# A change to a kernel

A Trainium2 kernel in raw Bass. Each change is traced through the code before it is run; then its result is given, and at the end why.

## The inputs

From the reference program:

~~~python
D_MODEL = 1024
BATCH = 1
SEQ = 256
DEPTH = 2
N_HEADS = 8
N_KV_HEADS = 2
HEAD_DIM = 64
ATTN_WIDTH = N_HEADS * HEAD_DIM
KV_WIDTH = N_KV_HEADS * HEAD_DIM
WINDOW = 128
ROT_DIM = HEAD_DIM // 4
ROPE_THETA = 500000.0
HGRN_HEADS = 4
HGRN_HEAD_DIM = 128
HGRN_WIDTH = HGRN_HEADS * HGRN_HEAD_DIM
CHUNK = 64
NORM_EPS = 1e-6
MASK_VALUE = -1e30
SPLITS = (ATTN_WIDTH, KV_WIDTH, KV_WIDTH, ATTN_WIDTH,
          HGRN_WIDTH, HGRN_WIDTH, HGRN_WIDTH, HGRN_WIDTH,
          D_MODEL, D_MODEL)
IN_WIDTH = 2 * ATTN_WIDTH + 2 * KV_WIDTH + 4 * HGRN_WIDTH + 2 * D_MODEL
DEPTH_2 = 1
N_ATT_HEADS = 8
ATT_WIDTH = N_ATT_HEADS * HEAD_DIM
Q_BLOCK = 128
CONV_WIDTH = 512
CONV_K = 3
N_GROUPS = 4
EXPERTS_PER_GROUP = 4
N_EXPERTS = N_GROUPS * EXPERTS_PER_GROUP
TOP_K_IN_GROUP = 2
D_EXPERT = 256
PLE_DIM = 256
EPS = 1e-6
NEG_INF = -1e30
PROJ_SIZES = (ATT_WIDTH, ATT_WIDTH, ATT_WIDTH, N_ATT_HEADS,
              CONV_WIDTH, CONV_WIDTH, CONV_WIDTH, D_MODEL, D_MODEL)
def setup_inputs(seed=0):
    out = dict(first_inputs(seed))
    for name, value in second_inputs(seed + 1).items():
        if name != "x":
            out[name + "_2"] = value
    return out
def setup_inputs(seed=0):
    import zlib
    import numpy as np
    out = dict(_drawn_inputs(seed))
    spreads = {}
    factors = {'attn_sinks': 8.0,
     'lb_logits': 6.515,
     'q_norm_g_2': 3.968,
     'k_norm_g_2': 4.785,
     'b_rg_2': 3.176,
     'b_re_2': 21.435,
     'ple_norm_g_2': 6.364}
    for name, (base, spread) in spreads.items():
        noise = np.random.default_rng([zlib.crc32(name.encode()), seed]).standard_normal(out[name].shape)
        drawn = base * np.exp(spread * noise) if base else spread * noise
        out[name] = __import__('jax').numpy.asarray(drawn.astype(out[name].dtype))
    for name, factor in factors.items():
        out[name] = (out[name] * factor).astype(out[name].dtype)
    return out
~~~

## The kernel

This version passes the check below. Parts that the changes do not touch are left out, as marked.

~~~python
from contextlib import ExitStack
import numpy as np
import concourse.bass as bass
from concourse import mybir
F32 = mybir.dt.float32
F32R = mybir.dt.float32r
I32 = mybir.dt.int32
U8 = mybir.dt.uint8
U32 = mybir.dt.uint32
ALU = mybir.AluOpType
ACT = mybir.ActivationFunctionType
AX = mybir.AxisListType.X
P = 128
TT = 2
D = 1024
HEAD = 64
KT = D // P
W = 512
RING = 3
# ... lines 20 to 44 left out
TM = T2 + NT2
EXPERTS = 16
STEPS = 16
# ... lines 48 to 54 left out
EXPERT_TILES = step_tiles()
AT_TILE = {key: TM + 1 + i for i, key in enumerate(EXPERT_TILES)}
TG = TM + 1 + len(EXPERT_TILES)
# ... lines 58 to 63 left out
def half(s):
# ... lines 65 to 68 left out
assert all(len(windows(s)) == 2 or BANKS[s] not in (BANKS[s - 1], BANKS[s + 1] if s + 1 < STEPS else None)
# ... lines 70 to 77 stand in the diff
LAST_PIECES = [(0, 0, W), (1, 0, W // 2), (1, W // 2, W)]
# ... lines 79 to 85 left out
def raw_slot(t):
    return t % RING if t < TM + RING else t - TM if t < TM + RAWS else raw_slot(t - RAWS)
# ... lines 88 to 97 left out
def loads_of(t):
    return sum(raw_slot(u) == raw_slot(t) for u in range(t + 1))
# ... lines 100 to 109 left out
        self.base = base
# ... lines 111 to 113 left out
    def turn(self, name, layer=0):
        i = self.names.index(name)
        pair = (self.first + i) % 2
        return pair, layer * self.per[pair] + self.base[pair] + i // 2 + 1
# ... lines 118 to 120 left out
    at, out = first, {}
# ... lines 122 to 127 left out
AUX2 = Turns(JOBS2, [AUX1.base[p] + 2 * AUX1.per[p] for p in range(2)], 1)
# ... lines 129 to 141 left out
def build(nc, A, out):
    ctx = ExitStack()
    with ctx:
# ... lines 145 to 148 left out
        raw = sb("raw", [P, RING, 2048])
# ... lines 150 to 153 left out
        hT_hi = sb("hT_hi", [P, KT, TT * P], F32R)
# ... lines 155 to 160 stand in the diff
        ga = sb("ga", [P, KT, TT * P])
# ... lines 162 to 180 left out
        ident = sb("ident", [P, P])
# ... lines 182 to 193 left out
        ones = sb("ones", [P, P])
# ... lines 195 to 205 left out
        bias = sb("bias", [P, 28])
# ... lines 207 to 210 left out
        def late(name, shape, dt=F32, at=None):
            size = 4
            for n in shape[1:]:
                size *= n
            where = place[0] if at is None else at
            if at is None:
                place[0] += size
                assert place[0] <= arena_end
            return nc.alloc_sbuf_tensor_at("sb_" + name, shape, dt, offset=where)
        wf_hi, wf_lo = (late(f"wf_{n}", [P, KT, P], F32R, at=s_ring_at + i * 4 * KT * P) for i, n in enumerate(("hi", "lo")))
# ... lines 221 to 226 stand in the diff
        sil = late("sil", [P, 2, 2, 256])
        hid = late("hid", [P, 2, 2, 256])
        y_hi = [None, late("y1_hi", [P, D], F32R, at=pair_at)]
        y_lo = [None, late("y1_lo", [P, D], F32R, at=pair_at + 4 * D)]
        pick = late("pick", [P, TT, 256], F32R)
        pick_T = late("pick_T", [P, 2, 256], F32R)
        iota1 = late("iota1", [P, 256])
# ... lines 234 to 261 left out
        tri = sc128[:, 0:256]
# ... lines 263 to 268 left out
        wf_twice = wf[:, :, :].unsqueeze(2).broadcast_to([P, KT, 2, 8])
# ... lines 270 to 276 stand in the diff
        x_hi, x_lo = (t[:, :].rearrange("p (t k q) -> p t k q", t=TT, k=KT) for t in (w_hi3, w_lo3))
        def quarter(t, k):
            return t.rearrange("p (m k n) -> p k m n", m=2, k=4)[:, k]
        def part(first, *shape):
            n = 1
            for m in shape:
                n *= m
            out = small[:, first:first + n]
            if len(shape) == 2:
                return out.rearrange("p (a b) -> p a b", a=shape[0])
# ... lines 287 to 306 stand in the diff
        hid_half = [xm[:, 256 * i:256 * (i + 1)] for i in range(2)]
        low_factors = late("low_factors", [P, 24])[:, 0:17]
        all_ids = late("all_ids", [P, 256]).rearrange("p (j k n) -> p j k n", j=4, k=4)
        slot_id, group_id = part(764, 2), part(766, 4)
        not_below = part(774, 4, 4)
        def shifts_of(t):
            base = t[:, 0, 1:2]
            return bass.AP(tensor=base.tensor, offset=base.offset, ap=[list(base.ap[0]), [8, TT], [1, 4], [1, 4]])
        mm = [ctx.enter_context(nc.psum_tensor(f"mm{i}", [P, 1024], F32)) for i in range(2)]
        aux = [ctx.enter_context(nc.psum_tensor(f"aux{i}", [P, 1024], F32)) for i in range(2)]
# ... lines 317 to 322 left out
        def other_rows(w):
            return own_rows(1 - w)
# ... lines 325 to 331 left out
        raw_loaded = [sem(f"raw_loaded{i}") for i in range(RAWS)]
# ... lines 333 to 341 left out
        names = ("ident_ready", "iota_ready", "amask_ready", "cols_ready", "setup_pe", "lb_in", "lb_exp",
# ... lines 343 to 350 left out
                 "pT_lo_ready", "x_part", "wr_ready", "logits_T_ready", "logits_ready", "xT_ready", "x_hi_ready", "x_lo_ready", "router_ready", "shift_ready", "exp_ready", "use_ready", "use_counted",
                 "ffn_gain_in", "iota_done", "consts_ready", "ghot_ready", "rank_ready", "total_ready", "order_ready", "pick_ready", "slot_diag_ready",
# ... lines 353 to 359 stand in the diff
        def tile_width(tile):
# ... lines 361 to 370 left out
        def load_rows(engine, some, loaded):
            for name, src in some:
                a = COL_AT[name]
                dst = colrows[a:a + COL_COUNT[name], :]
                if src.shape[1] < P:
                    dst = dst.rearrange("r (two c) -> r two c", two=2)
                    src = src.unsqueeze(1).broadcast_to([1, 2, HEAD])
# ... lines 378 to 384 left out
        def _(sp):
            def load(t, halves, sofar):
                sp.wait_ge(lo_split, sofar + 1)
                sp.sem_inc(S["load_begun"], 1)
# ... lines 389 to 440 left out
            src = A["w_ple_2"].rearrange("(k p) n -> p k n", p=P)
            dst = raws[raw_slot(TM)].rearrange("p (k n) -> p k n", n=D)
            load_late(TM, [(dst[:, k], src[:, k]) for k in range(2)])
            sp.wait_ge(S["order_ready"], 1)
            expert = []
            for key in EXPERT_TILES:
                kind, s = key
                t = AT_TILE[key]
                if kind == "up0":
                    if s == 1:
                        sp.wait_ge(S["order_ready"], 2)
                    expert.append(sp.value_load(order_i[0:1, column(s):column(s) + 1], min_val=0, max_val=EXPERTS - 1))
                part = {"up0": 0, "up1": 1, "down": "down"}[kind]
                pieces = expert_halves(t, expert[s], part)
                if t == TM + 1:
                    sp.wait_ge(lo_split, RING + raw_before(t) + 1)
# ... lines 457 to 464 stand in the diff
                load_late(TG + i, halves(TG + i, tile))
            for i, (tt, a, b) in enumerate(OUT_PIECES):
                sp.wait_ge(S["final_ready"], i + 1)
                sp.dma_start(out[tt * P:(tt + 1) * P, a:b], x[:, tt, a:b]).then_inc(S["out_done"], 16)
            sp.wait_ge(S["out_done"], 16 * len(OUT_PIECES))
        @block.gpsimd
        def _(pool):
            angle_count = [0]
            def step(ins):
                angle_count[0] += 1
                ins.then_inc(S["angle_chain"], 1)
                pool.wait_ge(S["angle_chain"], angle_count[0])
# ... lines 477 to 511 left out
            for b in (1, 3):
                i = pool.affine_select(out=amask[:, b, :], in_=amask[:, b, :], compare_op=ALU.is_ge, fill=MASKED,
                                       base=0, pattern=[[-1, P]], channel_multiplier=1)
# ... lines 515 to 525 left out
            pool.memset(selneg, 0.0).then_inc(S["pool_chain"], 1)
            pool.memset(tri, 1.0).then_inc(S["pool_chain"], 1)
            pool.wait_ge(S["pool_chain"], 4)
            sel3 = selneg.rearrange("h (g c) -> h g c", g=8)
            pool.affine_select(out=sel3, in_=sel3, compare_op=ALU.not_equal, fill=-1.0, base=0,
                               pattern=[[-1, 8], [0, P]], channel_multiplier=1).then_inc(S["pool_chain"], 1)
            pool.wait_ge(S["pool_chain"], 5)
            pool.affine_select(out=sel3, in_=sel3, compare_op=ALU.not_equal, fill=-1.0, base=-64,
# ... lines 534 to 539 stand in the diff
            pool.iota(counted[:, 280:344], pattern=[[1, 4], [4, 4], [1, 4]], base=1, channel_multiplier=0).then_inc(S["pool_chain"], 1)
            pool.wait_ge(S["pool_chain"], 6)
            pool.tensor_copy(next_ids.rearrange("p k n -> p (k n)"), counted[:, 280:344]).then_inc(S["pool_chain"], 1)
            pool.wait_ge(S["pool_chain"], 7)
# ... lines 544 to 552 left out
            pool.wait_ge(S["x_hi_ready"], 2)
# ... lines 554 to 560 stand in the diff
                                   ).then_inc(S["quarter_ready"], 1)
        @block.tensor
        def _(pe):
            pe.sem_inc(tile_done, RING)
            for p in range(2):
                pe.sem_inc(mm_free[p], 1)
                pe.sem_inc(aux_free[p], 1)
# ... lines 568 to 704 left out
            def pv(turn, u, n, vpart, shared):
                pe.wait_ge(S["pT_ready"], n * 3 + (u + 1))
                ps = begin(turn)
# ... lines 708 to 718 left out
                else:
                    for c in range(2):
                        for kt in range(2):
                            for odd in range(2):
                                i = 2 * c + odd
                                last = pe.matmul(ps[64 * odd:64 * odd + 64, c * P:(c + 1) * P], vpart(unit_heads(u)[i], kt),
                                                 p_of[:, 2 * i + kt, :], start=kt == 0, stop=kt == 1, skip_group_check=True)
                end(turn, last)
            def keep_busy(times):
                for i in range(times):
                    pe.matmul(aux[0][:, W:W + P], ident[:], ident[:], start=True, stop=True)
            pe.wait_ge(S["ident_ready"], 1)
            keep_busy(4)
            pe.wait_ge(in_norm_w, 16)
            pe.transpose(mm[1][:, 0:2 * KT], colrows[0:2 * KT, :], ident[0:2 * KT, 0:2 * KT]).then_inc(S["setup_pe"], 1)
            keep_busy(2)
            pe.wait_ge(in_x[0], 16)
            begin((1, 1))
            for k in range(4):
                for tt in range(TT):
                    last = pe.transpose(aux[1][:, k * 256 + tt * P:k * 256 + (tt + 1) * P], x[:, tt, k * P:(k + 1) * P], ident[:])
                if k == 1:
                    last.then_inc(S["x_half_T"], 1)
            end((1, 1), last)
            keep_busy(2)
            for L in range(2):
                def job(name):
                    return AUX1.turn(name, L)
                def level(j):
                    name = f"L{j}"
                    pe.wait_ge(S["W_ready"], level_count(j, L))
                    ps = begin(job(name))
# ... lines 751 to 926 left out
            def late_transposes():
                ps = begin(job("R1"))
# ... lines 929 to 936 left out
            def ranks():
                pe.wait_ge(S["ghot_ready"], 1)
                ps = aux[1]
# ... lines 940 to 953 stand in the diff
                pe.wait_ge(S["use_ready"], 2)
                ps = aux[0]
                pe.matmul(ps[:, W:W + 8], tri[:, 0:P], used_hot.rearrange("p t g -> p (t g)"), start=True, stop=False,
                          skip_group_check=True)
# ... lines 958 to 966 left out
            pe.wait_ge(lo_split, TM + RING + 1)
# ... lines 968 to 976 left out
            uses()
# ... lines 978 to 983 stand in the diff
            pe.wait_ge(S["x_lo_ready"], 3)
            for h in range(2):
# ... lines 986 to 1006 left out
            def up(s, part):
# ... lines 1008 to 1028 left out
                for k in range(4):
# ... lines 1030 to 1035 left out
                    for w in windows(s):
# ... lines 1037 to 1040 left out
                        last = pe.matmul(dst, a_lo, q[0][:, k], start=False, stop=part == 1 and k == 3,
                                         skip_group_check=True)
                last.then_inc(tile_done, 1)
            def hidden_T(s):
                pe.wait_ge(S["hid_ready"], s + 1)
                if s >= 1:
                    pe.wait_ge(S["eT_lo_ready"], s)
                for k in range(2):
                    for w in windows(s):
                        last = pe.transpose(aux[1][:, W + k * 256 + w * P:W + k * 256 + (w + 1) * P],
                                            hid_of(s, w)[:, k * P:(k + 1) * P], ident[:])
                last.then_inc(S["eT_ready"], 1)
            def down(s):
                t = AT_TILE["down", s]
                pe.wait_ge(lo_split, nth_split(t) + RING + 1)
                pe.wait_ge(S["eT_lo_ready"], s + 1)
# ... lines 1057 to 1063 stand in the diff
                            last = products(mm[w][:, c * W:(c + 1) * W], lhs, k, w,
                                            [q[:, k, c * W:(c + 1) * W] for q in parts],
                                            s == 0 and k == 0, s == LAST_STEP[w] and k == 1)
                        if s == STEPS - 1 and c == 0:
                            last.then_inc(S["y_half"], 1)
                last.then_inc(tile_done, 1)
            for s in range(STEPS):
# ... lines 1071 to 1079 stand in the diff
            down(STEPS - 2)
            down(STEPS - 1)
            def scatter(w, c):
                bank = aux[0] if c == 0 else mm[0]
                pe.wait_ge(S["y_lo_ready"], 2 if w == 0 else 3 + c)
                for tt in range(TT):
                    for i, y in enumerate((y_hi[w], y_lo[w])):
                        last = pe.matmul(bank[:, tt * W:(tt + 1) * W], pick_T[:, w, tt * P:(tt + 1) * P],
                                         y[:, c * W:(c + 1) * W], start=w == 0 and i == 0, stop=w == 1 and i == 1,
                                         skip_group_check=True)
# ... lines 1090 to 1129 left out
        def _(act):
# ... lines 1131 to 1135 left out
            def link(ins):
                chain[0] += 1
                ins.then_inc(S["act_chain"], 1)
                act.wait_ge(S["act_chain"], chain[0])
# ... lines 1140 to 1419 left out
            def hi_late(t):
                act.wait_ge(raw_loaded[raw_slot(t)], 32 * loads_of(t))
                if split_before(t) is not None:
                    act.wait_ge(tile_done, RING + split_before(t) + 1)
                else:
                    act.wait_ge(S["gather_ready"], 4)
                act.activation(his[split_slot(t)], raws[raw_slot(t)], ACT.Copy).then_inc(hi_split, 1)
# ... lines 1427 to 1465 left out
            def high_quarter(t, k):
                ins = act.activation(quarter(his[split_slot(t)], k), quarter(raws[raw_slot(t)], k), ACT.Copy)
                ins.then_inc(S["quarter_hi"] if k < 3 else hi_split, 1)
# ... lines 1469 to 1473 left out
            gathered_high(0)
# ... lines 1475 to 1485 stand in the diff
            gathered_high(3)
            act.wait_ge(raw_loaded[raw_slot(TM + 2)], 32 * loads_of(TM + 2))
            act.wait_ge(tile_done, RING + split_before(TM + 2) + 1)
# ... lines 1489 to 1491 left out
            def silu(s):
                act.wait_ge(tile_done, RING + AT_TILE["up1", s] + 1)
                if whole(s):
                    w = half(s)
                    act.activation(sil[own_rows(w), s % 2, w, :], bank_of(s, w)[other_rows(w), 0:256], ACT.Silu,
                                   scale=low_factors[other_rows(w), 16:17]).then_inc(S["sil_ready"], 1)
                    return
                for w in windows(s):
                    ins = act.activation(sil[:, s % 2, w, :], bank_of(s, w)[:, 0:256], ACT.Silu, scale=slots[:, w, 16:17])
# ... lines 1501 to 1512 stand in the diff
                if w == 0:
                    act.wait_ge(tile_done, RING + AT_TILE["down", LAST_STEP[0]] + 1)
                act.activation(y_hi[w][:, cs], mm[w][:, cs], ACT.Copy).then_inc(S["y_hi_ready"], 1)
            def hi_until(s, done):
# ... lines 1517 to 1519 left out
            done = hi_until(0, 2)
            act.wait_ge(S["slots_taken"], 1)
            silu(0)
            for s in range(1, STEPS):
# ... lines 1524 to 1539 stand in the diff
                    act.wait_ge(S["tail_T_ready"], kk // 2 + 1)
                act.activation(hT_hi[:, kk, :], tail_T(kk), ACT.Copy, scale=gains_of("ple_norm")[:, kk:kk + 1]
                               ).then_inc(hT_hi_ready, 1)
            hi_late(TG + 3)
# ... lines 1544 to 1547 left out
            act.wait_ge(tile_done, TG + (RING + 2))
            for tt in range(TT):
                act.activation(pg[:, tt, 0:W], aux[0][:, tt * W:(tt + 1) * W], ACT.Sigmoid, scale=r[:, tt:tt + 1]
                               ).then_inc(S["pg_ready"], 1)
# ... lines 1552 to 1559 left out
        def _(dve):
            chain = [0]
            def link(ins):
                chain[0] += 1
                ins.then_inc(S["dve_chain"], 1)
                dve.wait_ge(S["dve_chain"], chain[0])
# ... lines 1566 to 1570 left out
            def tt_(out_, a, b, op):
                return dve.tensor_tensor(out_, a, b, op)
            def ts_(out_, a, s1, op0, s2=None, op1=None):
                if op1 is None:
                    return dve.tensor_scalar(out_, a, s1, None, op0)
                return dve.tensor_scalar(out_, a, s1, s2, op0, op1)
# ... lines 1577 to 1865 left out
                    dve.sem_inc(S["level_seen"], 1)
# ... lines 1867 to 2113 left out
            def constants():
# ... lines 2115 to 2120 left out
                for i in range(1, 4):
                    ins = dve.memset(not_below[:, i, 0:i], -0.5)
                link(ins)
                link(dve.memset(four_long, 1.0))
# ... lines 2125 to 2130 stand in the diff
                    ins = tt_(fold, fold, ident[:, 32 * j:32 * j + 20], ALU.add)
# ... lines 2132 to 2140 left out
            def split_low(t):
                dve.wait_ge(hi_split, nth_split(t) + RING + 1)
                tt_(los[split_slot(t)], raws[raw_slot(t)], his[split_slot(t)].bitcast(F32), ALU.subtract).then_inc(lo_split, 1)
# ... lines 2144 to 2149 left out
            dve.sem_inc(mm_free[1], 1)
# ... lines 2151 to 2155 left out
            dve.wait_ge(S["router_ready"], 1)
# ... lines 2157 to 2248 stand in the diff
                link(tt_(full2, is_at.unsqueeze(1).broadcast_to([P, TT, 4, 4]), ghot.unsqueeze(2).broadcast_to([P, TT, 4, 4]), ALU.mult))
                link(dve.tensor_reduce(at_hot, full2, AX, ALU.add))
                tt_(weights[:, :, 0:16].rearrange("p t (j k) -> p t j k", k=4), at_hot.unsqueeze(3).broadcast_to([P, TT, 4, 4]),
                    picked.unsqueeze(2).broadcast_to([P, TT, 4, 4]), ALU.mult)
# ... lines 2253 to 2260 left out
            def low_quarter(t, k):
                if k < 3:
                    dve.wait_ge(S["quarter_hi"], 3 * (t - TM - 1) + k + 1)
                else:
                    dve.wait_ge(hi_split, t + RING + 1)
                tt_(quarter(los[split_slot(t)], k), quarter(raws[raw_slot(t)], k), quarter(his[split_slot(t)], k).bitcast(F32), ALU.subtract
                    ).then_inc(S["quarter_lo"] if k < 3 else lo_split, 1)
# ... lines 2268 to 2270 left out
            for k in range(1, 4):
                low_quarter(TM + 1, k)
            gathered_low(2)
            gathered_low(3)
# ... lines 2275 to 2285 stand in the diff
            def hidden(s):
# ... lines 2287 to 2302 left out
                                                   op0=ALU.mult, op1=ALU.mult)
# ... lines 2304 to 2315 stand in the diff
                cs = slice(c * W, (c + 1) * W)
                dve.wait_ge(S["y_hi_ready"], 2 * w + c + 1)
                tt_(y_lo[w][:, cs], mm[w][:, cs], y_hi[w][:, cs].bitcast(F32), ALU.subtract).then_inc(S["y_lo_ready"], 1)
            def low_until(s, done):
# ... lines 2320 to 2327 stand in the diff
                hidden(s)
                if s == 1:
# ... lines 2330 to 2343 stand in the diff
                bank = (aux[0] if c == 0 else mm[0])[:, :].rearrange("p (t n) -> p t n", t=TT)
                tt_(xs, xs, bank[:, :, 256 * m:256 * (m + 1)], ALU.add).then_inc(x_ready, 1)
# ... lines 2346 to 2386 left out
~~~

## The check

Each version is built for the chip and then run in the instruction-level simulator with its race detector on. The run must end, and the outputs must be finite and agree with the reference within bounds. A version can fail by a data race, a semaphore race, a deadlock, NaN or inf, wrong values, a read of memory that it has not written, or a refusal by the build. The simulator fills memory that was never written with NaN and refuses most reads of bytes that still belong to an earlier tile.

## Change 1, to the kernel above

~~~diff
--- before.py
+++ after.py
@@ -70,8 +70,8 @@
            for s in range(1, STEPS))
 assert all(len(windows(s)) == 1 or BANKS[s - 1] in (None, 2) and BANKS[s + 1] == 2
            for s in range(1, STEPS - 1)) and BANKS[1] == 2
-SPLITS_BEFORE = [5, 7, 8, 10, 12, 14, 15, 18, 20, 23, 25, 27, 31, 32, 34, 37]
-RAWS = 5
+SPLITS_BEFORE = [5, 7, 8, 10, 12, 14, 15, 18, 20, 23, 25, 27, 31, 32, 34, 36]
+RAWS = 6
 LAST_STEP = [max(s for s in range(STEPS) if w in windows(s)) for w in range(2)]
 WHOLE_TILES = [AT_TILE["up%d" % part, s] for s in range(STEPS) if half(s) is not None for part in range(2)]
 EXPERT_SPLITS = [t for t in range(TM + 1, TG) if t not in WHOLE_TILES]
@@ -155,6 +155,7 @@
         hT_lo = sb("hT_lo", [P, KT, TT * P], F32R)
         aT_hi = sb("aT_hi", [P, 4, TT * P], F32R)
         aT_lo = sb("aT_lo", [P, 4, TT * P], F32R)
+        bT_at = (nc.sbuf_base + 31) // 32 * 32
         bT_hi = sb("bT_hi", [P, 4, TT * P], F32R)
         bT_lo = sb("bT_lo", [P, 4, TT * P], F32R)
         arena = (nc.sbuf_base + 31) // 32 * 32
@@ -221,6 +222,7 @@
         w_hi3 = late("w_hi3", [P, 2048], F32R)
         w_lo3 = late("w_lo3", [P, 2048], F32R)
         raw3 = late("raw3", [P, 2048])
+        raw5 = late("raw5", [P, 2048], at=bT_at)
         pl_t = late("pl_t", [P, TT, D])
         pg_t = late("pg_t", [P, TT, D])
         pair_at = place[0]
@@ -270,7 +272,7 @@
         p_tok = g[:, :, 0:256]
         logits_T = E[1][:, 512:512 + 256]
         pl, pg = pl_t, pg_t
-        raws = [raw[:, i, :] for i in range(RING)] + [raw3[:, :], pg_t[:, :, :].rearrange("p t n -> p (t n)")]
+        raws = [raw[:, i, :] for i in range(RING)] + [raw3[:, :], pg_t[:, :, :].rearrange("p t n -> p (t n)"), raw5[:, :]]
         his = [w_hi[:, i, :] for i in range(RING)] + [w_hi3[:, :]]
         los = [w_lo[:, i, :] for i in range(RING)] + [w_lo3[:, :]]
         xT = raw3[:, :].rearrange("p (k t) -> p k t", k=KT)
@@ -287,20 +289,26 @@
             if len(shape) == 3:
                 return out.rearrange("p (a b c) -> p a b c", a=shape[0], b=shape[1])
             return out
+        eT = [[a[:, 2 * i:2 * i + 2, :] for a in (aT_hi, aT_lo)] for i in range(2)]
         order_i = counted[:, 264:280]
-        logits, chosen, differs, over = part(0, TT, 20), part(40, TT, 4, 4), part(72, TT, 4, 4), part(104, TT, 4, 4)
-        picked, place_of, taken_of, used_of = part(136, TT, 4), part(144, TT, 4), part(152, TT, 4, 4), part(184, TT, 4, 4)
-        by_use, least_use, least, used = part(216, 4, 4), part(232, 4), part(236, 4, 4), part(252, TT)
+        logits, place_of, first_use = part(0, 5, TT, 4), part(40, 8, 4), part(72, 4, 4)
+        by_size_first, codes, keys, four_sizes = part(88, 4, 4), part(104, 4, 4), part(120, 4), part(124, 4)
+        picked, taken_of, used_of = part(136, TT, 4), part(152, 4, TT, 4), part(184, 4, TT, 4)
+        by_use, least_use, least = part(216, 4, 4), part(232, 4), part(236, 4, 4)
         used_hot, behind, pair_exps, least_of = part(254, TT, 4), part(262, TT, 4), part(270, TT, 4), part(278, TT, 4)
-        next_ids, of_first, ids_first, one_more = part(286, 4, 16), part(350, 4, 4), part(366, 4, 16), part(430, 4)
-        top, ghot = part(440, 10), part(790, TT, 4)
+        next_ids, ids = part(286, 4, 16), part(366, 4, 4)
+        top, hot_flat = part(440, 10), part(790, 8)
+        ghot = hot_flat.rearrange("p (g t) -> p t g", g=4)
         unequal, shifted, exps_ = part(836, 4), part(450, 40), part(490, 40)
+        sq_c = part(350, 4, 2)
         sq_a, sq_b, is_at = part(534, 4, 4), part(550, 4, 4), part(566, 4, 4)
         by_size, place_key, before = part(582, 4), part(586, 4), part(594, 4)
+        differs, over = (late(n, [P, 128]).rearrange("p (a b c) -> p a b c", a=8, b=4) for n in ("differs", "over"))
         firsts, firsts_so_far, four_long = (part(804 + 8 * i, 8) for i in range(3))
         fold = part(844, 20)
         slot_of_g, slot_of, share, both = part(598, TT, 4), part(606, TT), part(608, TT), part(610, TT)
         of_all = late("of_all", [P, 64]).rearrange("p (j g e) -> p j g e", j=4, g=4)
+        by_expert = part(616, 4, TT, 4)
         full, full2, four_twice, at_hot = part(616, TT, 4, 4), part(648, TT, 4, 4), part(680, TT, 8), part(864, TT, 4)
         weights, slots = part(696, TT, 17), part(730, 2, 17)
         hT_quarter = [xm[:, 512 + 512 * i:1024 + 512 * i].rearrange("p (k n) -> p k n", k=KT) for i in range(2)]
@@ -353,7 +361,7 @@
                  "weights_ready", "slots_ready", "slots_taken", "gather_ready", "ple_done", "ple_taken",
                  "pick_T_ready", "quarter_ready", "sil_ready", "hid_ready", "eT_ready", "eT_hi_ready", "eT_lo_ready", "y_hi_ready", "y_lo_ready",
                  "scatter_ready", "y_half", "tail_T_ready", "pg_half",
-                 "pg_ready", "final_ready", "out_done", "selneg_ready", "setup_chain", "angle_chain", "level_seen", "load_begun", "first_loaded0", "first_loaded1", "quarter_hi", "quarter_lo", "half_loaded0", "half_loaded1", "first_quarter", "x_half_T", "half_hi", "half_lo",
+                 "pg_ready", "final_ready", "out_done", "selneg_ready", "setup_chain", "angle_chain", "level_seen", "load_begun", "sizes_ready", "places_ready", "quarter_hi", "quarter_lo", "half_loaded0", "half_loaded1", "first_quarter", "x_half_T", "half_hi", "half_lo",
                  "dve_chain", "act_chain", "pool_chain")
         S = {n: sem(n) for n in names}
         block = ctx.enter_context(nc.Block())
@@ -457,8 +465,7 @@
                     for half in range(2):
                         for dst, src in pieces:
                             c = slice(half * W, (half + 1) * W)
-                            sp.dma_start(dst[:, c], src[:, c]).then_inc(S["first_loaded%d" % half], 16)
-                    sp.sem_inc(raw_loaded[raw_slot(t)], 32)
+                            sp.dma_start(dst[:, c], src[:, c]).then_inc(raw_loaded[raw_slot(t)] if half else S["half_loaded0"], 16)
                 else:
                     load_late(t, pieces)
             for i, tile in enumerate(group_tiles("w_pg_2", 0, W, KT) + group_tiles("w_pg_2", W, W, KT)):
@@ -534,6 +541,8 @@
                                pattern=[[-1, 8], [0, P]], channel_multiplier=1).then_inc(S["selneg_ready"], 1)
             pool.affine_select(out=tri[:, 0:P], in_=tri[:, 0:P], compare_op=ALU.is_ge, fill=0.0, base=0,
                                pattern=[[1, P]], channel_multiplier=-1)
+            pool.affine_select(out=tri[:, P:2 * P], in_=tri[:, P:2 * P], compare_op=ALU.is_ge, fill=0.0, base=0,
+                               pattern=[[-1, P]], channel_multiplier=1)
             pool.wait_ge(S["aT_lo_ready"], 5)
             pool.iota(counted[:, 0:256], pattern=[[1, 256]], base=1, channel_multiplier=0).then_inc(S["iota_done"], 1)
             pool.iota(counted[:, 256:258], pattern=[[P, 2]], base=1, channel_multiplier=1).then_inc(S["iota_done"], 1)
@@ -554,7 +563,25 @@
             late_low(0)
             pool.wait_ge(S["x_hi_ready"], 3)
             late_low(1)
+            pool.wait_ge(S["sizes_ready"], 1)
+            pool.tensor_scalar(keys, by_size, 3.0, -3.0, ALU.is_equal, ALU.mult)
+            pool.tensor_tensor(four_sizes, unequal, group_id, ALU.add).then_inc(S["pool_chain"], 1)
+            pool.wait_ge(S["pool_chain"], 8)
+            pool.tensor_tensor(place_key, keys, by_size, ALU.add).then_inc(S["pool_chain"], 1)
+            pool.wait_ge(S["pool_chain"], 9)
+            pool.tensor_tensor(sq_b, place_key.unsqueeze(1).broadcast_to([P, 4, 4]), place_key.unsqueeze(2).broadcast_to([P, 4, 4]),
+                               ALU.subtract).then_inc(S["pool_chain"], 1)
+            pool.wait_ge(S["pool_chain"], 10)
+            pool.tensor_scalar(sq_b, sq_b, 0.0, None, ALU.is_lt).then_inc(S["pool_chain"], 1)
+            pool.wait_ge(S["pool_chain"], 11)
+            pool.tensor_tensor(sq_b, sq_b, four_sizes.unsqueeze(1).broadcast_to([P, 4, 4]), ALU.mult).then_inc(S["pool_chain"], 1)
+            pool.wait_ge(S["pool_chain"], 12)
+            pool.tensor_tensor(sq_c, sq_b[:, :, 0:2], sq_b[:, :, 2:4], ALU.add).then_inc(S["pool_chain"], 1)
+            pool.wait_ge(S["pool_chain"], 13)
+            pool.tensor_tensor(before, sq_c[:, :, 0], sq_c[:, :, 1], ALU.add).then_inc(S["places_ready"], 1)
             pool.wait_ge(hT_lo_ready, 7 * KT)
+            for w in range(2):
+                pool.memset(hid_half[w][other_rows(w), :], 0.0)
             for w, after, c in ((1, 1, slice(192, 256)), (0, 6, slice(0, 64))):
                 pool.wait_ge(S["hid_ready"], after)
                 pool.tensor_tensor(hT_quarter[w], hT_hi[:, :, c].bitcast(F32), hT_lo[:, :, c].bitcast(F32), ALU.add
@@ -940,14 +967,14 @@
                 pe.matmul(ps[:, 16:20], ones[:], ghot[:, 0, :], start=True, stop=False)
                 pe.matmul(ps[:, 16:20], ones[:], ghot[:, 1, :], start=False, stop=True).then_inc(S["total_ready"], 1)
                 ps = aux[0]
-                pe.matmul(ps[:, 0:8], tri[:, 0:P], ghot.rearrange("p t g -> p (t g)"), start=True, stop=False,
+                pe.matmul(ps[:, 0:8].rearrange("p (t g) -> p t g", t=TT), tri[:, P:2 * P], ghot, start=True, stop=False,
                           skip_group_check=True)
-                pe.matmul(ps[:, 4:8], ones[:], ghot[:, 0, :], start=False, stop=True, skip_group_check=True
+                pe.matmul(ps[:, 0:4], ones[:], ghot[:, 1, :], start=False, stop=True, skip_group_check=True
                           ).then_inc(S["rank_ready"], 1)
             def uses():
                 pe.wait_ge(S["use_ready"], 1)
                 for tt in range(TT):
-                    last = pe.matmul(aux[1][:, W:W + 16], ones[:], taken_of[:, tt].rearrange("p g e -> p (g e)"),
+                    last = pe.matmul(aux[1][:, W:W + 16].rearrange("p (g e) -> p g e", e=4), ones[:], taken_of[:, :, tt],
                                      start=tt == 0, stop=tt == 1)
                 last.then_inc(S["use_counted"], 1)
             def used_ranks():
@@ -978,6 +1005,7 @@
             ple(1, 0, 1)
             ple(1, 1, 0)
             used_ranks()
+            keep_busy(4)
             ple(1, 1, 1).then_inc(tile_done, 1)
             pe.wait_ge(S["pick_ready"], 2)
             pe.wait_ge(S["x_hi_ready"], 3)
@@ -1057,7 +1085,7 @@
                 if s == 0:
                     pe.wait_ge(S["pick_T_ready"], 1)
                 parts = tile_parts(t, D)
-                lhs = bT if s % 2 else aT
+                lhs = eT[s % 2]
                 for w in windows(s):
                     for c in range(2):
                         for k in range(2):
@@ -1071,9 +1099,11 @@
                 if s == 1:
                     slot_products()
                 up(s, 0)
-                if s >= 1:
+                if s >= 2:
                     hidden_T(s - 1)
                 up(s, 1)
+                if s == 1:
+                    hidden_T(0)
                 if s >= 2:
                     down(s - 2)
             hidden_T(STEPS - 1)
@@ -1475,11 +1505,11 @@
             act.wait_ge(S["shift_ready"], 1)
             act.activation(exps_[:, :], shifted[:, :], ACT.Exp).then_inc(S["exp_ready"], 1)
             act.wait_ge(tile_done, RING + split_before(TM + 1) + 1)
-            act.wait_ge(S["first_loaded0"], 32)
+            act.wait_ge(S["half_loaded0"], 16 * 3 + 32)
             high_quarter(TM + 1, 0)
             gathered_high(1)
             high_quarter(TM + 1, 1)
-            act.wait_ge(S["first_loaded1"], 32)
+            act.wait_ge(raw_loaded[raw_slot(TM + 1)], 32 * loads_of(TM + 1))
             high_quarter(TM + 1, 2)
             high_quarter(TM + 1, 3)
             gathered_high(2)
@@ -1501,12 +1531,12 @@
                 ins.then_inc(S["sil_ready"], 1)
             def eT_part(t, s):
                 if len(windows(s)) == 2:
-                    return t[:, 0:2, :].rearrange("p a b -> p (a b)"), aux[1][:, W:2 * W]
+                    return t.rearrange("p a b -> p (a b)"), aux[1][:, W:2 * W]
                 c = slice(0, P) if windows(s) == (0,) else slice(P, 2 * P)
-                return t[:, 0:2, c], aux[1][:, W:2 * W].rearrange("p (a b) -> p a b", a=2)[:, :, c]
+                return t[:, :, c], aux[1][:, W:2 * W].rearrange("p (a b) -> p a b", a=2)[:, :, c]
             def eT_high(s):
                 act.wait_ge(S["eT_ready"], s + 1)
-                dst, src = eT_part(bT_hi if s % 2 else aT_hi, s)
+                dst, src = eT_part(eT[s % 2][0], s)
                 act.activation(dst, src, ACT.Copy).then_inc(S["eT_hi_ready"], 1)
             def y_high(w, c):
                 cs = slice(c * W, (c + 1) * W)
@@ -1524,16 +1554,17 @@
                 done = hi_until(s, done)
                 eT_high(s - 1)
                 silu(s)
+            hi_late(AT_TILE["down", STEPS - 2])
             hi_late(AT_TILE["down", STEPS - 1])
             eT_high(STEPS - 1)
             for c in range(2):
                 y_high(0, c)
             hi_late(TG)
-            hi_late(TG + 1)
             act.wait_ge(S["y_half"], 1)
             y_high(1, 0)
             act.wait_ge(tile_done, RING + AT_TILE["down", 15] + 1)
             y_high(1, 1)
+            hi_late(TG + 1)
             hi_late(TG + 2)
             for kk in range(KT):
                 if kk % 2 == 0:
@@ -2125,6 +2156,7 @@
                 link(dve.memset(four_long.rearrange("p (t n) -> p t n", t=TT)[:, :, 0:1], 0.0))
                 dve.wait_ge(in_small, 16 * 5)
                 dve.memset(wr[:, :, 20:32], 0.0)
+                ts_(codes.rearrange("p g e -> p (g e)"), next_ids[:, 0], -8192.0, ALU.add)
                 tt_(fold, ident[:, 0:20], ident[:, 32:52], ALU.add)
                 link(tt_(wr[:, :, 0:20], wr[:, :, 0:20], gains_of("ffn_norm").unsqueeze(2).broadcast_to([P, KT, 20]), ALU.mult))
                 for j in (2, 3):
@@ -2157,92 +2189,84 @@
             dve.tensor_copy(logits_T, aux[AUX2.turn("R0")[0]][:, 0:256]).then_inc(S["logits_T_ready"], 1)
             dve.wait_ge(S["logits_ready"], 1)
             for tt in range(TT):
-                ins = dve.scalar_tensor_tensor(out=logits[:, tt, :], in0=aux[AUX2.turn("R0")[0]][:, W + 32 * tt:W + 32 * tt + 20],
-                                               scalar=r[:, tt:tt + 1], in1=bias[:, 8:28], op0=ALU.mult, op1=ALU.add)
+                ins = dve.scalar_tensor_tensor(
+                    out=logits[:, :, tt, :],
+                    in0=aux[AUX2.turn("R0")[0]][:, W + 32 * tt:W + 32 * tt + 20].rearrange("p (s f) -> p s f", f=4),
+                    scalar=r[:, tt:tt + 1], in1=bias[:, 8:28].rearrange("p (s f) -> p s f", f=4), op0=ALU.mult, op1=ALU.add)
             link(ins)
-            fives = logits.rearrange("p t (s f) -> p (t s) f", f=4)
+            fives = logits.rearrange("p s t f -> p (s t) f")
             link(dve.tensor_reduce(top, fives, AX, ALU.max))
-            top_group = top.rearrange("p (t s) -> p t s", t=TT)[:, :, 0:1].broadcast_to([P, TT, 4])
-            link(tt_(firsts.rearrange("p (t n) -> p t n", t=TT), logits[:, :, 0:4], top_group, ALU.is_equal))
+            link(tt_(firsts.rearrange("p (t n) -> p t n", t=TT), logits[:, 0], top[:, 0:TT].unsqueeze(2).broadcast_to([P, TT, 4]),
+                     ALU.is_equal))
             link(dve.tensor_tensor_scan(firsts_so_far, four_long, firsts, 0.0, ALU.mult, ALU.add))
-            dve.scalar_tensor_tensor(out=ghot.rearrange("p t n -> p (t n)"), in0=firsts_so_far, scalar=1.0, in1=firsts,
-                                     op0=ALU.is_equal, op1=ALU.mult).then_inc(S["ghot_ready"], 1)
-            dve.wait_ge(S["ghot_ready"], 1)
-            hot_by_expert = ghot.unsqueeze(3).broadcast_to([P, TT, 4, 4])
-            by_group = logits[:, :, 4:20].rearrange("p t (g e) -> p t g e", e=4)
-            link(tt_(chosen, by_group, hot_by_expert, ALU.mult))
-            link(dve.tensor_reduce(picked, chosen.rearrange("p t g e -> p t e g"), AX, ALU.add))
-            link(tt_(differs, picked.unsqueeze(2).broadcast_to([P, TT, 4, 4]), picked.unsqueeze(3).broadcast_to([P, TT, 4, 4]),
+            dve.scalar_tensor_tensor(out=ghot, in0=firsts_so_far.rearrange("p (t n) -> p t n", t=TT), scalar=1.0,
+                                     in1=firsts.rearrange("p (t n) -> p t n", t=TT), op0=ALU.is_equal, op1=ALU.mult
+                                     ).then_inc(S["ghot_ready"], 1)
+            by_group = logits[:, 1:5].rearrange("p g t e -> p (g t) e")
+            link(tt_(differs, by_group.unsqueeze(2).broadcast_to([P, 8, 4, 4]), by_group.unsqueeze(3).broadcast_to([P, 8, 4, 4]),
                      ALU.subtract))
             link(dve.scalar_tensor_tensor(out=over, in0=differs, scalar=1e30,
-                                          in1=not_below.unsqueeze(1).broadcast_to([P, TT, 4, 4]), op0=ALU.mult, op1=ALU.is_gt))
+                                          in1=not_below.unsqueeze(1).broadcast_to([P, 8, 4, 4]), op0=ALU.mult, op1=ALU.is_gt))
             link(dve.tensor_reduce(place_of, over, AX, ALU.add))
-            for tt in range(TT):
-                ins = dve.scalar_tensor_tensor(out=taken_of[:, tt], in0=place_of[:, tt:tt + 1, :].broadcast_to([P, 4, 4]), scalar=2.0,
-                                               in1=hot_by_expert[:, tt], op0=ALU.is_lt, op1=ALU.mult)
-            ins.then_inc(S["use_ready"], 1)
+            dve.wait_ge(S["ghot_ready"], 1)
+            dve.scalar_tensor_tensor(out=taken_of.rearrange("p g t e -> p (g t) e"), in0=place_of, scalar=2.0,
+                                     in1=hot_flat.unsqueeze(2).broadcast_to([P, 8, 4]), op0=ALU.is_lt, op1=ALU.mult
+                                     ).then_inc(S["use_ready"], 1)
             totals = aux[1][:, 16:20]
             dve.wait_ge(S["total_ready"], 1)
             link(dve.scalar_tensor_tensor(out=unequal, in0=totals, scalar=4.0, in1=group_id, op0=ALU.mult, op1=ALU.subtract))
-            of_g = unequal.unsqueeze(2).broadcast_to([P, 4, 4])
-            of_h = unequal.unsqueeze(1).broadcast_to([P, 4, 4])
-            link(tt_(sq_a, of_h, of_g, ALU.is_ge))
-            link(dve.tensor_reduce(by_size, sq_a, AX, ALU.add))
-            link(tt_(is_at, by_size.unsqueeze(1).broadcast_to([P, 4, 4]), iota1[:, 0:4].unsqueeze(2).broadcast_to([P, 4, 4]),
-                     ALU.is_equal))
+            link(tt_(sq_a, unequal.unsqueeze(1).broadcast_to([P, 4, 4]), unequal.unsqueeze(2).broadcast_to([P, 4, 4]), ALU.is_ge))
+            dve.tensor_reduce(by_size, sq_a, AX, ALU.add).then_inc(S["sizes_ready"], 1)
+            dve.wait_ge(S["sizes_ready"], 1)
+            link(dve.scalar_tensor_tensor(out=by_size_first, in0=by_size.unsqueeze(2).broadcast_to([P, 4, 4]), scalar=8192.0, in1=codes,
+                                          op0=ALU.mult, op1=ALU.add))
             dve.wait_ge(S["use_counted"], 1)
-            link(dve.scalar_tensor_tensor(out=by_use, in0=aux[1][:, W:W + 16].rearrange("p (g e) -> p g e", e=4), scalar=4.0,
-                                          in1=group_id.unsqueeze(1).broadcast_to([P, 4, 4]), op0=ALU.mult, op1=ALU.add))
+            uses = aux[1][:, W:W + 16].rearrange("p (g e) -> p g e", e=4)
+            link(dve.scalar_tensor_tensor(out=first_use, in0=uses, scalar=16.0, in1=by_size_first, op0=ALU.mult, op1=ALU.add))
+            link(dve.tensor_reduce(order_i[:, 0:1], first_use.rearrange("p g e -> p (g e)"), AX, ALU.min))
+            dve.tensor_scalar(order_i[:, 0:1], order_i[:, 0:1], 15, None, ALU.bitwise_and).then_inc(S["order_ready"], 1)
+            link(dve.scalar_tensor_tensor(out=by_use, in0=uses, scalar=16.0, in1=codes, op0=ALU.mult, op1=ALU.add))
             link(dve.tensor_reduce(least_use, by_use, AX, ALU.min))
             link(tt_(least, by_use, least_use.unsqueeze(2).broadcast_to([P, 4, 4]), ALU.is_equal))
-            link(tt_(of_first, is_at[:, 0, :].unsqueeze(2).broadcast_to([P, 4, 4]), least, ALU.mult))
-            link(tt_(ids_first, next_ids, of_first.rearrange("p g e -> p (g e)").unsqueeze(1).broadcast_to([P, 4, 16]), ALU.mult))
-            link(dve.tensor_reduce(one_more, ids_first, AX, ALU.add))
-            dve.tensor_copy(order_i[:, 0:4], one_more).then_inc(S["order_ready"], 1)
-            link(tt_(used_of, taken_of, least.unsqueeze(1).broadcast_to([P, TT, 4, 4]), ALU.mult))
-            link(dve.tensor_reduce(used, used_of.rearrange("p t g e -> p t (g e)"), AX, ALU.add))
-            tt_(used_hot, ghot, used.unsqueeze(2).broadcast_to([P, TT, 4]), ALU.mult).then_inc(S["use_ready"], 1)
-            link(dve.scalar_tensor_tensor(out=place_key, in0=by_size, scalar=3.0, in1=by_size, op0=ALU.not_equal, op1=ALU.mult))
-            link(tt_(sq_b, place_key.unsqueeze(1).broadcast_to([P, 4, 4]), place_key.unsqueeze(2).broadcast_to([P, 4, 4]), ALU.is_lt))
-            link(tt_(sq_b, sq_b, totals.unsqueeze(1).broadcast_to([P, 4, 4]), ALU.mult))
-            link(dve.tensor_reduce(before, sq_b, AX, ALU.add))
-            link(ts_(one_more, totals, 1.0, ALU.add))
+            link(tt_(used_of, taken_of, least.unsqueeze(2).broadcast_to([P, 4, TT, 4]), ALU.mult))
+            dve.tensor_reduce(used_hot.rearrange("p t g -> p g t"), used_of, AX, ALU.add).then_inc(S["use_ready"], 1)
             dve.wait_ge(S["rank_ready"], 1)
-            link(tt_(behind, one_more.unsqueeze(1).broadcast_to([P, TT, 4]), aux[0][:, 0:8].rearrange("p (t n) -> p t n", t=TT),
-                     ALU.subtract))
-            link(dve.scalar_tensor_tensor(out=behind, in0=used.unsqueeze(2).broadcast_to([P, TT, 4]), scalar=0.0, in1=behind,
+            dve.wait_ge(S["use_ready"], 2)
+            link(dve.scalar_tensor_tensor(out=behind, in0=used_hot, scalar=0.0, in1=aux[0][:, 0:8].rearrange("p (t n) -> p t n", t=TT),
                                           op0=ALU.is_equal, op1=ALU.mult))
-            link(tt_(behind, behind, before.unsqueeze(1).broadcast_to([P, TT, 4]), ALU.add))
+            dve.wait_ge(S["places_ready"], 1)
+            link(dve.scalar_tensor_tensor(out=behind, in0=before.unsqueeze(1).broadcast_to([P, TT, 4]), scalar=0.25, in1=behind,
+                                          op0=ALU.mult, op1=ALU.add))
             dve.wait_ge(S["use_counted"], 2)
             link(tt_(slot_of_g, aux[0][:, W:W + 8].rearrange("p (t n) -> p t n", t=TT), behind, ALU.add))
             link(tt_(slot_of_g, slot_of_g, ghot, ALU.mult))
             link(dve.tensor_reduce(slot_of, slot_of_g, AX, ALU.add))
             for tt in range(TT):
                 ts_(pick[:, tt, :], iota1[:], slot_of[:, tt:tt + 1], ALU.is_equal).then_inc(S["pick_ready"], 1)
+            link(tt_(is_at, by_size.unsqueeze(1).broadcast_to([P, 4, 4]), iota1[:, 0:4].unsqueeze(2).broadcast_to([P, 4, 4]),
+                     ALU.is_equal))
             link(tt_(of_all, is_at.unsqueeze(3).broadcast_to([P, 4, 4, 4]), least.unsqueeze(1).broadcast_to([P, 4, 4, 4]), ALU.mult))
-            for j in range(1, 4):
+            for j in range(4):
                 ins = tt_(all_ids[:, j], next_ids, of_all[:, j].rearrange("p g e -> p (g e)").unsqueeze(1).broadcast_to([P, 4, 16]),
                           ALU.mult)
             link(ins)
-            link(dve.tensor_reduce(ids_first.rearrange("p k n -> p (k n)")[:, 0:12].rearrange("p (j k) -> p j k", j=3),
-                                   all_ids[:, 1:4], AX, ALU.add))
-            dve.tensor_copy(order_i[:, 4:16], ids_first.rearrange("p k n -> p (k n)")[:, 0:12]).then_inc(S["order_ready"], 1)
+            link(dve.tensor_reduce(ids, all_ids, AX, ALU.add))
+            dve.tensor_copy(order_i[:, 1:16], ids.rearrange("p j k -> p (j k)")[:, 1:16]).then_inc(S["order_ready"], 1)
             tt_(shifted.rearrange("p (s f) -> p s f", f=4), fives, top.unsqueeze(2).broadcast_to([P, 10, 4]), ALU.subtract
                 ).then_inc(S["shift_ready"], 1)
-            ex = exps_.rearrange("p (t s f) -> p t s f", t=TT, f=4)
+            ex = exps_.rearrange("p (s t f) -> p s t f", t=TT, f=4)
             def expert_weights():
                 dve.wait_ge(S["exp_ready"], 1)
-                link(tt_(full, ex[:, :, 1:5, :], hot_by_expert, ALU.mult))
-                link(dve.tensor_reduce(picked, full.rearrange("p t g e -> p t e g"), AX, ALU.add))
-                link(dve.scalar_tensor_tensor(out=pair_exps, in0=place_of, scalar=2.0, in1=picked, op0=ALU.is_lt, op1=ALU.mult))
-                link(dve.tensor_reduce(share, ex[:, :, 0, :], AX, ALU.add))
+                link(tt_(by_expert, ex[:, 1:5], taken_of, ALU.mult))
+                link(dve.tensor_reduce(pair_exps, by_expert.rearrange("p g t e -> p t e g"), AX, ALU.add))
+                link(dve.tensor_reduce(share, ex[:, 0], AX, ALU.add))
                 link(dve.tensor_reduce(both, pair_exps, AX, ALU.add))
                 link(tt_(share, share, both, ALU.mult))
                 link(dve.reciprocal(share, share))
                 link(tt_(share, share, r[:, :], ALU.mult))
                 link(tt_(four_twice.rearrange("p t (i e) -> p t i e", i=2), pair_exps.unsqueeze(2).broadcast_to([P, TT, 2, 4]),
                          share.unsqueeze(2).unsqueeze(3).broadcast_to([P, TT, 2, 4]), ALU.mult))
-                link(tt_(full2, least.unsqueeze(1).broadcast_to([P, TT, 4, 4]), hot_by_expert, ALU.mult))
+                link(tt_(full2, least.unsqueeze(1).broadcast_to([P, TT, 4, 4]), ghot.unsqueeze(3).broadcast_to([P, TT, 4, 4]), ALU.mult))
                 link(dve.tensor_reduce(least_of, full2.rearrange("p t g e -> p t e g"), AX, ALU.add))
                 link(tt_(full, shifts_of(four_twice), least_of.unsqueeze(2).broadcast_to([P, TT, 4, 4]), ALU.mult))
                 link(dve.tensor_reduce(picked, full, AX, ALU.add))
@@ -2275,11 +2299,8 @@
             for k in range(4):
                 low_quarter(TM + 2, k)
             expert_weights()
-            for t in EXPERT_SPLITS[2:SPLITS_BEFORE[0]]:
-                split_low(t)
+            split_low(TM + 3)
             dve.wait_ge(S["slots_ready"], 1)
-            for w in range(2):
-                dve.memset(hid_half[w][other_rows(w), :], 0.0)
             dve.tensor_copy(low_factors[:, :], aux[1][:, W + 64:W + 81])
             link(dve.tensor_copy(slots, aux[1][:, W:W + 64].rearrange("p (w n) -> p w n", w=2)[:, :, 0:17]))
             dve.sem_inc(S["slots_taken"], 1)
@@ -2304,12 +2325,12 @@
                 ins.then_inc(S["hid_ready"], 1)
             def eT_part(t, s):
                 if len(windows(s)) == 2:
-                    return t[:, 0:2, :].rearrange("p a b -> p (a b)"), aux[1][:, W:2 * W]
+                    return t.rearrange("p a b -> p (a b)"), aux[1][:, W:2 * W]
                 c = slice(0, P) if windows(s) == (0,) else slice(P, 2 * P)
-                return t[:, 0:2, c], aux[1][:, W:2 * W].rearrange("p (a b) -> p a b", a=2)[:, :, c]
+                return t[:, :, c], aux[1][:, W:2 * W].rearrange("p (a b) -> p a b", a=2)[:, :, c]
             def eT_rest(s):
                 dve.wait_ge(S["eT_hi_ready"], s + 1)
-                lo_, hi_ = (bT_lo, bT_hi) if s % 2 else (aT_lo, aT_hi)
+                hi_, lo_ = eT[s % 2]
                 dst, src = eT_part(lo_, s)
                 tt_(dst, src, eT_part(hi_, s)[0].bitcast(F32), ALU.subtract).then_inc(S["eT_lo_ready"], 1)
             def y_low(w, c):
@@ -2320,8 +2341,9 @@
                 for t in EXPERT_SPLITS[done:SPLITS_BEFORE[s]]:
                     split_low(t)
                 return SPLITS_BEFORE[s]
-            done = SPLITS_BEFORE[0]
+            split_low(TM + 4)
             hidden(0)
+            done = 4
             for s in range(1, STEPS):
                 done = low_until(s, done)
                 eT_rest(s - 1)
@@ -2330,14 +2352,15 @@
                     for w in range(2):
                         ins = ts_(pick_T[:, w, :], mm[0][:, 0:256], slot_id[:, w:w + 1], ALU.is_equal)
                     ins.then_inc(S["pick_T_ready"], 1)
+            split_low(AT_TILE["down", STEPS - 2])
+            eT_rest(STEPS - 1)
             split_low(AT_TILE["down", STEPS - 1])
-            eT_rest(STEPS - 1)
             for c in range(2):
                 y_low(0, c)
             split_low(TG)
-            split_low(TG + 1)
             for c in range(2):
                 y_low(1, c)
+            split_low(TG + 1)
             def add_piece(c, m):
                 dve.wait_ge(S["scatter_ready"], c + 1)
                 xs = x[:, :, c * W + 256 * m:c * W + 256 * (m + 1)]
~~~

### Trace

1. Hunks in order.
 - Tables: `RAWS` 5→6, last `SPLITS_BEFORE` 37→36.
 - Allocation: `bT_at`; `raw5` aliased over `bT_hi`/`bT_lo`; `raws` gains slot 5.
 - Views in `small`: `logits`, `place_of`, `taken_of`, `codes`, `keys`, `ids`, `sq_c`; `eT` in the halves of `aT`; `differs`, `over` become late tensors.
 - Semaphores: `first_loaded0/1` go, `sizes_ready`, `places_ready` come.
 - SP: the first expert tile signals `half_loaded0` and `raw_loaded`.
 - Pool: second half of `tri`, a chain for `before`, memsets of `hid_half`.
 - PE: ranks from behind, new layouts in `uses`, `keep_busy(4)` after `used_ranks()`, `down` through `eT`, `hidden_T(0)` moved.
 - ACT: new load waits, `eT`, reordered late splits.
 - DVE: `codes`, routing rewritten, memsets gone, splits reordered.

2. Raw slots. `raw_slot` gives TM+3→3, TM+4→4, TM+5→5, TM+6→`raw_slot(TM)`. `raw5` is 2048·4 = 8192 bytes; `bT_hi` and `bT_lo` are 4·256·4 = 4096 each, so it covers exactly the pair. `down` no longer uses `bT`. SP loads expert tiles only after `order_ready` 1, which follows the router and so the layers' use of `bT`. Closed by `sp.wait_ge(S["order_ready"], 1)`.

3. Slot 4 is `pg_t`. With 48 expert tiles TG = TM+49, so TG+3 is offset 52, 52 mod 6 = 4: the last tile now lands in `pg_t`. ACT writes `pg[:, tt, 0:W]` after `tile_done` TG+RING+2, that is after TG+1. Does DVE's low split of TG+3 finish reading first? ACT's own `hi_late(TG+3)` comes earlier. The DVE tail and ACT lines 1544 to 1547 are left out, so this stays open as a possible fault.

4. `eT`. `eT[0]` takes rows 0:2 of `aT`, `eT[1]` rows 2:4, each with (hi, lo). `eT_rest` unpacks `hi_, lo_` in that order. For s=1 PE issues up0, up1, `hidden_T(0)`; for s=2 up0, `hidden_T(1)`, up1, `down(0)`. ACT's `silu(0)` and DVE's `hidden(0)` need up1 of step 0 and `slot_products()`, which PE issues before `hidden_T(0)`. On DVE the splits TM+3, TM+4 precede `hidden(0)`, and `done = 4` resumes at TM+5 if no early tile is whole. No cycle is visible.

5. First load. Half 1 gives two 16s to `raw_loaded`, the same 32 as the removed `sem_inc`. ACT's wait for 48+32 on `half_loaded0` depends on the earlier total of 48, whose increments are left out.

6. Layouts in `small`. `logits` 0–40, `place_of` 40–72, `first_use` 72–88, `by_size_first` 88–104, `codes` 104–120, `keys` 120–124, `four_sizes` 124–128, `picked` 136–144, `taken_of` 152–184, `used_of` 184–216. None overlap. `by_expert` shares 616–648 with `full`, but `link` finishes its reduction before `full` is written. `hot_flat` at index g·2+t matches `place_of` at (g t).

7. First order entry. `codes` is an id minus 8192; `by_size`=1 gives 16·uses + id, at most 4096+15, below the next rank's 8192. The minimum masked with 15 is the id. `by_use` uses the same codes, so ties choose the same expert. Whether `column(0)` is 0, and which wait in `constants()` orders `next_ids`, is left out.

8. Pool chain. `keys + by_size` turns rank 3 into 0, as the old product did. `four_sizes` is 4·totals and DVE multiplies by 0.25. Seven earlier printed increments make the waits 8 to 13 line up, if lines 544 to 552 add none. `places_ready` orders `before`. The `hid_half` memsets precede the `quarter_ready` increments on the same queue; lines 1008 to 1040, where PE would wait for them, are mostly left out.

9. Ranks. The new `tri[:, P:2 * P]` is 1 for k ≥ m, so the matmul counts tokens from m to the tile's end, and tile 0 adds tile 1's total. That equals totals+1 minus the old inclusive rank. The algebra closes.

10. `keep_busy(4)`. Its printed body is `pe.matmul(aux[0][:, W:W + P], ident[:], ident[:], start=True, stop=True)`. It therefore writes columns 512–639 of `aux[0]`, in its second bank. Who else owns that bank then? `used_ranks()` sets `ps = aux[0]` and writes `ps[:, W:W + 8]`, columns 512–519. DVE reads them after `dve.wait_ge(S["use_counted"], 2)` by `tt_(slot_of_g, aux[0][:, W:W + 8]...)`.

11. Does anything hold PE until that read is over? The calls are `used_ranks()`, `keep_busy(4)`, `ple(1, 1, 1)`, and only then `pe.wait_ge(S["pick_ready"], 2)`, the first printed wait that follows from the read. `keep_busy` has no wait of its own. The second `use_counted` comes from `used_ranks()`, so DVE can start reading only when PE has already reached the busy matmuls. A wait for the read inside the tail of `used_ranks()` (lines 958 to 966) would make the later `pick_ready` wait largely redundant; no printed line suggests one.

12. Consequence. The Trainium skill's PSUM page says a TensorE write and a VectorE read in one bank and quadrant at once is a collision, and that `start`-type matmuls overwrite. Here even the bytes are shared: ranks become identity entries if the matmul wins. Earlier `keep_busy` calls stand in setup, before any rank sits in `aux[0]`. The old order had only `ple(1, 1, 1)` at this point. The suspicion does not close.

13. Other operands. The reduce to int32 `order_i` is a minimum, not an accumulation; the and uses an integer immediate. `differs` and `over` add 1024 bytes to the late area, whose limit is not printed.

14. Ranking. The `pg_t` alias, `codes` and the 48 count rest on unseen lines. The overwrite of `aux[0][:, W:W + 8]` against DVE's read rests on printed ones and is met first, at routing. Wrong slots could follow, but the detector should report the unordered PE write against the DVE read before any value is compared. The forecast is a data race in PSUM.

Verdict before the run: it fails with a data race (chance of passing: 12 in 100).

### Result

The version failed with a data race.

~~~text
PsumBankConflict: PSUM bank conflict (core 0): DVE READ(aux0) and the earlier PE WRITE(aux0) both use PSUM bank 5, partitions 0-31, and nothing orders them: the earlier instruction is PE instruction #3331 and engine DVE is only synchronized with PE instructions through #3327.
Prior Instruction I-4729 :  PE Matmult out=[dt.float32@aux0_set+512:[[1024, 128], [1, 128]]] in=[dt.float32@sb_ident_set:[[128, 128], [1, 128]], dt.float32@sb_ident_set:[[128, 128], [1, 128]]] start_tensor_calc=True stop_tensor_calc=True tile_size=(128, 128) tile_position=(0, 0) 
Current Instruction I-7964 : DVE TensorTensor wait:S[use_counted]>=2 out=[dt.float32@sb_small_66_set+598:[[872, 128], [1, 8]]] in=[dt.float32@aux0_set+512:[[1024, 128], [1, 8]], dt.float32@sb_small_66_set+262:[[872, 128], [1, 8]]] op=AluOpType.add  update:S[dve_chain]++1
~~~

## Trying a fix

Steps 10 to 12 found it: PE #3331 is a busy matmul at `aux0`+512, DVE's I-7964 reads `slot_of_g`'s operand there, and DVE knows PE only through #3327. The busy writes must precede the rank group, behind its `use_ready` wait.

~~~diff
--- before.py
+++ after.py
@@ -980,4 +980,5 @@
             def used_ranks():
                 pe.wait_ge(S["use_ready"], 2)
+                keep_busy(4)
                 ps = aux[0]
                 pe.matmul(ps[:, W:W + 8], tri[:, 0:P], used_hot.rearrange("p t g -> p (t g)"), start=True, stop=False,
@@ -1006,5 +1007,4 @@
             ple(1, 1, 0)
             used_ranks()
-            keep_busy(4)
             ple(1, 1, 1).then_inc(tile_done, 1)
             pe.wait_ge(S["pick_ready"], 2)
~~~

The four busy matmuls now use the bank under the same wait as the rank matmul, whose `start=True` then overwrites columns 512 to 519. The second `use_counted` follows them in PE order, so DVE's read is ordered after every write. No semaphore count or space changes. The remaining risk is a fault hidden behind this one: the `pg_t` slot, the `half_loaded0` total, or the moved `hid_half` memsets, which rest on left-out lines. Chance of passing: 75 in 100.

The patched version failed with a data race.

~~~text
RaceCondition: Serialization hazard (Pool instruction with Q7 core 0 writing SBUF partitions 64-79 then Pool instruction with Q7 core 4 writing SBUF partitions 64-79): the earlier instruction is Pool instruction #78 and engine Pool is only synchronized with Pool instructions through #77 when the current instruction issues; two Q7 cores both reading, or both writing, the same 16 SBUF partitions at the same time can corrupt data and hang the Pool engine (seen on trn2 hardware). Make the Pool engine wait for the earlier instruction's completion before it issues the current one.
Earlier instruction:
I-1019 :  PL Memset wait:S[hT_lo_ready]>=56 out=[dt.float32@sb_xm_set+131072:[[2048, 64], [1, 256]]] mode=Const constant=0 
Current instruction:
[cut]
~~~

### A second try, on top of the first

The PSUM conflict is gone, so the first patch held; another fault that it hid now shows. Pool #78, I-1019, is the change's `pool.memset(hid_half[w][other_rows(w), :], 0.0)` for w=0: offset 131072 is 64 rows of 2048, so it starts at partition 64, and core 0 writes 64-79. The current instruction is cut; it is likely the following `pool.tensor_tensor(hT_quarter[w], ...)`, which starts at partition 0, so that its core 4 writes 64-79. Its `hid_ready` wait does not cover #78, and Pool is synchronized only through #77. The two memsets themselves use disjoint partitions. A repair can make Pool wait for the memsets before any full-height instruction. `pool_chain` stands at 13 after `sq_c`; one increment per memset makes 15. Waiting there keeps the memsets on Pool. No other printed Pool instruction writes only the upper rows.

~~~diff
--- before.py
+++ after.py
@@ -582,5 +582,6 @@
             pool.wait_ge(hT_lo_ready, 7 * KT)
             for w in range(2):
-                pool.memset(hid_half[w][other_rows(w), :], 0.0)
+                pool.memset(hid_half[w][other_rows(w), :], 0.0).then_inc(S["pool_chain"], 1)
+            pool.wait_ge(S["pool_chain"], 15)
             for w, after, c in ((1, 1, slice(192, 256)), (0, 6, slice(0, 64))):
                 pool.wait_ge(S["hid_ready"], after)
~~~

Both memsets are complete before Pool issues the first `hT_quarter` instruction, so no two cores share partitions 64-79. Every `quarter_ready` increment now also follows the zeroes. The count 15 rests on 13 after `sq_c`; a left-out increment would weaken the wait, but cannot block it. The wait adds no cycle, since the memsets need only `hT_lo_ready`. Faults later in the run may still be hidden, above all the raw slot that lands in `pg_t` and the order of the last splits. Chance of passing: 77 in 100.

The patched version passed the check.

The run confirms both patches together in the simulator; the patched version was not run on a chip. It cures both faults: each pair of accesses is ordered. The first patch gives up busy matmuls after the rank group. Its "must precede" is too strong: a bank that nobody else uses then would serve, or a wait for `pick_ready` before the busy matmuls, if no left-out line closes a cycle through that wait. That the two memsets are on "disjoint partitions" rests partly on the left-out `own_rows`. The later instruction of the second message is cut, so that it is the `hT_quarter` one is inferred from the core numbers and the printed order; the passing run agrees with it. The memsets could also return to DVE.

## Why change 1 failed

Two engines on one PSUM bank and quadrant need an order, as the message and the Trainium skill's PSUM page state. A chip could be harmed: where the two accesses overlap, that page gives an error and mostly wrong read data, and a `start=True` matmul that lands before the read also overwrites the ranks. Before the change no busy matmuls stood here.

The second fault has its own rule. The Trainium skill's GPSIMD page says that consecutive Pool instructions are no barrier between Q7 cores. The message adds that two cores writing the same 16 partitions can corrupt data and hang the engine. Before the change DVE did these memsets.

The trace in hindsight. Steps 10 to 12 decided the first fault, with the right pair and cause. Step 8 is false in "Seven earlier printed increments": five are printed (two memsets, one `affine_select`, the `iota`, the `tensor_copy`); seven follows from the existing wait for 7. Step 9's "That equals totals+1 minus the old inclusive rank" holds only for a token that belongs to the group; for any other token the new count is one lower, and the product with `ghot` removes that entry, so its conclusion stands. Step 8 also left the `hid_half` memsets on queue order, and the first try's run showed that this is not enough between Q7 cores. The doubts of step 3 on `pg_t`, step 5 on 48+32 and step 7 on `column(0)` rested on left-out lines; the patched version leaves all three alone and its simulator run passes.

To carry over. When filler matmuls are added to keep the PE busy, check which other engine may still read or write the PSUM bank and quadrants they write. A semaphore signalled by the preceding matmul only permits that access to begin, so it does not protect it from the filler. When work moves to Pool, check also whether neighbouring instructions start at different partitions: queue order does not keep their Q7 cores apart.
